# A change to a kernel

A Trainium2 kernel in Tile. Each change is traced through the code before it is run; then its result is given, and at the end why.

## The inputs

From the reference program:

~~~python
D_MODEL = 2048
BATCH = 1
SEQ = 256
DEPTH = 2
N_MEM = 256
NUM_MIXERS = 2
N_A = (DEPTH + 1) // 2
N_B = DEPTH // 2
MIX_WIDTH = (3 * D_MODEL) // 4
XA_HEADS = 4
XA_WIDTH = D_MODEL - MIX_WIDTH
XA_DIM = XA_WIDTH // XA_HEADS
HGRN_HEAD_DIM = 128
HGRN_HEADS = MIX_WIDTH // HGRN_HEAD_DIM
GLA_HEADS = 4
GLA_KEY_WIDTH = MIX_WIDTH // 2
GLA_DK = GLA_KEY_WIDTH // GLA_HEADS
GLA_DV = MIX_WIDTH // GLA_HEADS
GLA_GATE_RANK = 16
GLA_GATE_NORMALIZER = 16.0
CHUNK = 64
D_FF = ((8 * D_MODEL // 3 + 255) // 256) * 256
EPS = 1e-6
HGRN_IN = 4 * MIX_WIDTH + XA_WIDTH
GLA_IN = 2 * GLA_KEY_WIDTH + 2 * MIX_WIDTH + GLA_GATE_RANK + XA_WIDTH
kernel_name = "hgrn2_gla_interleaved_memxattn_trunk"
_drawn_inputs = setup_inputs
def setup_inputs(seed: int = 0) -> dict:
    key = jax.random.key(seed)
    ks = jax.random.split(key, 20)
    f32 = jnp.float32
    def nrm(k, shape, scale):
        return jax.random.normal(k, shape, f32) * scale
    def gain(k, shape):
        return 1.0 + 0.02 * jax.random.normal(k, shape, f32)
    return {
        "x": jax.random.normal(ks[0], (BATCH, SEQ, D_MODEL), f32),
        "mem": jax.random.normal(ks[1], (BATCH, N_MEM, D_MODEL), f32),
        "norm_mix": gain(ks[2], (DEPTH, D_MODEL)),
        "norm_ffn": gain(ks[3], (DEPTH, D_MODEL)),
        "norm_mem": gain(ks[4], (D_MODEL,)),
        "norm_final": gain(ks[5], (D_MODEL,)),
        "hgrn_w_in": nrm(ks[6], (N_A, D_MODEL, HGRN_IN), D_MODEL ** -0.5),
        "hgrn_lb_logits": nrm(ks[7], (N_A, MIX_WIDTH), 0.5),
        "hgrn_onorm": gain(ks[8], (N_A, HGRN_HEAD_DIM)),
        "gla_w_in": nrm(ks[9], (N_B, D_MODEL, GLA_IN), D_MODEL ** -0.5),
        "gla_w_gk": nrm(ks[10], (N_B, GLA_GATE_RANK, GLA_KEY_WIDTH), GLA_GATE_RANK ** -0.5),
        "gla_b_gk": nrm(ks[11], (N_B, GLA_KEY_WIDTH), 0.01),
        "gla_onorm": gain(ks[12], (N_B, GLA_DV)),
        "w_mem_kv": nrm(ks[13], (DEPTH, D_MODEL, 2 * XA_WIDTH), D_MODEL ** -0.5),
        "w_out": nrm(ks[14], (DEPTH, D_MODEL, D_MODEL), D_MODEL ** -0.5),
        "w_gate_up": nrm(ks[15], (DEPTH, D_MODEL, 2 * D_FF), D_MODEL ** -0.5),
        "w_down": nrm(ks[16], (DEPTH, D_FF, D_MODEL), D_FF ** -0.5),
    }
def setup_inputs(seed=0):
    import zlib
    import numpy as np
    out = dict(_drawn_inputs(seed))
    spreads = {}
    factors = {'norm_ffn': 2.727,
     'norm_mem': 8.0,
     'norm_final': 7.528,
     'hgrn_onorm': 4.132,
     'gla_b_gk': 25.355,
     'gla_onorm': 40.937}
    for name, (base, spread) in spreads.items():
        noise = np.random.default_rng([zlib.crc32(name.encode()), seed]).standard_normal(out[name].shape)
        drawn = base * np.exp(spread * noise) if base else spread * noise
        out[name] = __import__('jax').numpy.asarray(drawn.astype(out[name].dtype))
    for name, factor in factors.items():
        out[name] = (out[name] * factor).astype(out[name].dtype)
    return out
~~~

## The kernel

This version passes the check below. Parts that the changes do not touch are left out, as marked.

~~~python
from contextlib import ExitStack
import numpy as np
import concourse.bass as bass
import concourse.tile as tile
from concourse import mybir
from concourse._compat import with_exitstack
F32 = mybir.dt.float32
F32R = mybir.dt.float32r
BF16 = mybir.dt.bfloat16
U8 = mybir.dt.uint8
AF = mybir.ActivationFunctionType
ALU = mybir.AluOpType
AX = mybir.AxisListType
P = 128
T = 256
NT = T // P
D = 2048
KT = D // P
NQ = KT // 4
MIX = 1536
XA = 512
XH = 4
DFF = 5632
GR = 16
DK = 192
DV = 384
EPS = 1e-6
LEVELS = (1, 2, 4, 8, 16, 32, 64)
@with_exitstack
def trunk_kernel(ctx: ExitStack, tc: tile.TileContext, x, mem, norm_mix, norm_ffn, norm_mem,
# ... lines 31 to 33 left out
    const = ctx.enter_context(tc.tile_pool(name="const", bufs=1))
    wts = ctx.enter_context(tc.tile_pool(name="wts", bufs=1))
    away = ctx.enter_context(tc.tile_pool(name="away", bufs=1, space=bass.MemoryType.DRAM))
    opp = ctx.enter_context(tc.tile_pool(name="opp", bufs=8))
    work = ctx.enter_context(tc.tile_pool(name="work", bufs=1))
    small = ctx.enter_context(tc.tile_pool(name="small", bufs=4))
    psum = ctx.enter_context(tc.tile_pool(name="psum", bufs=8, space=bass.MemoryType.PSUM))
    def bank(name):
        return psum.tile([P, 512], F32, tag="bank", name=name)
    mm_ps = aux_ps = bank
    ident = const.tile([P, P], F32, name="ident")
# ... lines 45 to 47 left out
    for q, tg in enumerate(("F", "K", "Q", "sc")):
        mtok.append(work.tile([P, NT, 512], F32, tag=tg, name=f"mtok{q}"))
    def load_mem(q):
        nc.sync.dma_start(out=mtok[q], in_=mem_v[:, :, q * 512:(q + 1) * 512])
    load_mem(0)
    mrow = work.tile([P, P], F32, tag="T", name="mrow")
    nc.gpsimd.memset(mrow, 0.0)
    nc.sync.dma_start(out=mrow[0:KT, :], in_=norm_mem.rearrange("(k p) -> k p", p=P))
    prow = work.tile([P, P], F32, tag="scx", name="prow")
    nc.gpsimd.memset(prow, 0.0)
    h = const.tile([P, NT, D], F32, name="h")
    mask = const.tile([P, len(LEVELS) + 1, 64], U8, name="mask")
    mhalf = const.tile([P, 32], F32, name="mhalf")
    nc.vector.memset(mhalf, -0.5)
    gm = const.tile([P, KT], F32, name="gm")
# ... lines 63 to 65 left out
    pv = const.tile([P, P], F32, name="pv")
# ... lines 67 to 72 left out
    lbt = const.tile([P, 4, 12], F32, name="lbt")
    lb = lbt[:, 2, :]
    oml = lbt[:, 3, :]
    def load_x(i):
        x_v = x[0].rearrange("(t p) d -> p t d", p=P)
        nc.sync.dma_start(out=h[:, :, i * 512:(i + 1) * 512], in_=x_v[:, :, i * 512:(i + 1) * 512])
    def load_params():
# ... lines 80 to 86 left out
        for r0, src in rows:
            nc.sync.dma_start(out=prow[r0:r0 + src.shape[0], :], in_=src)
        bgk = gla_b_gk[0].rearrange("(h c) -> h c", c=DK)
        nc.sync.dma_start(out=prow[77:81, :], in_=bgk[:, 0:P])
        nc.sync.dma_start(out=prow[81:85, 0:DK - P], in_=bgk[:, P:DK])
        maskf = work.tile([P, len(LEVELS) + 1, 64], F32, tag="Q", name="maskf")
        nc.sync.dma_start(out=maskf, in_=c_mask)
# ... lines 94 to 106 left out
        def __init__(self, engine):
            self.engine = engine
        def __getattr__(self, name):
            func = getattr(self.engine, name)
            def issue(*args, **kwargs):
                ins = func(*args, **kwargs)
                if Engine.kept:
                    tc.keep_in_program_order(ins)
                return ins
            return issue
    pe, ve, ac = Engine(nc.tensor), Engine(nc.vector), Engine(nc.scalar)
    waiting = []
    def due(key, work):
        waiting.append((key, len(waiting), work))
        waiting.sort(key=lambda w: w[0])
    def mark(key):
        while waiting and waiting[0][0] <= key:
            waiting.pop(0)[2]()
    def rstd(ss, n, dim, name):
        v = small.tile([P, 8], F32, tag="rv", name=f"{name}_v")
        r = small.tile([P, 8], F32, tag="rr", name=f"{name}_r")
        ve.tensor_scalar(out=v[:, 0:n], in0=ss, scalar1=1.0 / dim, scalar2=EPS, op0=ALU.mult, op1=ALU.add)
        nc.gpsimd.tensor_tensor(out=r[:, 0:n], in0=v[:, 0:n], in1=mhalf[:, 0:n], op=ALU.pow)
        return r
    def square_sum(src, acc, name):
        junk = work.tile([P, 512], BF16, tag="junk", name=f"junk_{name}")
        ac.activation(out=junk[:, 0:src.shape[1]], in_=src, func=AF.Square, accum_out=acc)
    class Quad:
        def __init__(self, tag, name):
            self.h = opp.tile([P, 4, T], F32R, tag=tag, name=f"{name}h")
            self.l = opp.tile([P, 4, T], F32R, tag=tag, name=f"{name}l")
        def x(self, k, t):
            return self.h[:, k, t * P:(t + 1) * P], self.l[:, k, t * P:(t + 1) * P]
        def put(self, k, n, ps, gain=None):
            ho = self.h[:, k:k + n, :].rearrange("p k t -> p (k t)")
            lo = self.l[:, k:k + n, :].rearrange("p k t -> p (k t)")
            if gain is None:
                ac.activation(out=ho, in_=ps, func=AF.Copy)
                ve.tensor_tensor(out=lo, in0=ps, in1=ho.bitcast(F32), op=ALU.subtract)
            else:
                ac.activation(out=ho, in_=ps, func=AF.Copy, scale=gain)
                ve.scalar_tensor_tensor(out=lo, in0=ps, scalar=gain, in1=ho.bitcast(F32),
                                               op0=ALU.mult, op1=ALU.subtract)
    def transposes(srcs, name):
        ps = aux_ps(name)
        turns(ps, [src(t) for src in srcs for t in range(NT)])
        return ps
    def turns(ps, srcs):
        for i, src in enumerate(srcs):
            pe.matmul(ps[:, i * P:(i + 1) * P], src, ident, start=i == 0, stop=i == len(srcs) - 1,
                             is_transpose=True, skip_group_check=True)
    def make_quad(quad, src, gains, same=False):
        for j in range(2):
            ps = transposes([lambda t, k=2 * j + i: src(k, t) for i in range(2)], f"tp_{quad.h.name}{j}")
            if gains is None or same:
                quad.put(2 * j, 2, ps, gains(0) if gains else None)
            else:
                for i in range(2):
                    quad.put(2 * j + i, 1, ps[:, i * T:(i + 1) * T], gains(2 * j + i))
        return quad
    pending = []
    def later(*pieces):
        pending.extend(pieces)
    def step():
        if pending:
            piece = pending.pop(0)
            if piece:
                piece()
    def flush():
        while pending:
            step()
    n_w = [0]
    def side(shape, name):
        return wts.tile(shape, F32, tag="parts", name=name, bufs=6)
    def new_raw():
        i = n_w[0]
        n_w[0] += 1
        return i, wts.tile([P, 4, 512], F32, tag="raw", name=f"raw{i}", bufs=3)
    def split(src, name, by=2):
        n, m = src.shape[1:]
        if n == 1:
            both = wts.tile([P, 2, 1, 512], F32R, tag="part", name=f"parts{name}", bufs=2)
        else:
            both = wts.tile([P, 2, 2, 512], F32R, tag="parts", name=f"parts{name}", bufs=6)
        for k in range(0, n, by):
            j = min(k + by, n)
            ac.copy(out=both[:, 0, k:j, 0:m], in_=src[:, k:j, :])
            ve.tensor_tensor(out=both[:, 1, k:j, 0:m], in0=src[:, k:j, :],
                                    in1=both[:, 0, k:j, 0:m].bitcast(F32), op=ALU.subtract)
        return [(both[:, 0, k, 0:m], both[:, 1, k, 0:m]) for k in range(n)]
    def weights(w, k0, nk, c0, n):
        i, raw = new_raw()
        m = 1 if i == 0 else nk
        for j in range(0, nk, m):
            nc.sync.dma_start(out=raw[:, j:j + m, 0:n],
                              in_=w[(k0 + j) * P:(k0 + j + m) * P, c0:c0 + n].rearrange("(k p) c -> p k c", p=P))
        return [p for k in range(0, nk, 2) for p in split(raw[:, k:k + 2, 0:n], f"{i}_{k}", 1 if i == 0 else 2)]
    def project(quads, order, w, c0, n, name, parts=None, prep=None, by_tile=None, onto=None, key=None):
        parts = parts or [(0, n)]
        ps = [[mm_ps(f"{name}_{i}_{t}") for t in range(NT)] for i in range(len(parts))]
        if by_tile is None:
            groups = [([qi], range(NT)) for qi in range(len(order))]
        else:
            groups = [(range(len(order)), [t]) for t in range(NT)]
        got = {}
        for qis, ts in groups:
            for qi in qis:
# ... lines 214 to 216 left out
                if qi not in got:
                    got[qi] = weights(w, 4 * q, 4, c0, n)
                    if key is not None:
                        mark(key + qi)
                    if onto and qi == 0:
                        for t in range(NT):
                            ac.copy(out=ps[0][t], in_=onto(t))
                for k, (hi, lo) in enumerate(got[qi]):
                    if key is None and (k == 2 or (k == 0 and qi > 0)):
                        step()
                    first = qi == 0 and k == 0 and not onto
                    last = qi == len(order) - 1 and k == 3
                    for t in ts:
                        xh, xl = quads[q].x(k, t)
                        for i, (o, m) in enumerate(parts):
                            acc = ps[i][t][:, 0:m]
                            free = dict(skip_group_check=True) if onto else {}
                            pe.matmul(acc, xh, hi[:, o:o + m], start=first, stop=False, **free)
                            pe.matmul(acc, xh, lo[:, o:o + m], start=False, stop=False, **free)
                            pe.matmul(acc, xl, hi[:, o:o + m], start=False, stop=last, **free)
            if by_tile is not None:
                by_tile(ts[0], ps[0][ts[0]])
        return ps if len(parts) > 1 else ps[0]
    PAIRS = "SSOSSOSB"
    HOMES = (("hq", "hq"),) * 4 + (("F", "K"), ("T", "sc"), ("Q", None), ("v", "gate"))
    FACTORS = {"S": ("x10", "x00", "x01", "x11", "s", "d0", "u", "z"), "O": ("x10", "x00", "x01", "x11", "d0", "d1"),
               "B": ("x10", "x00", "x01", "x11", "s", "d0", "u", "z", "d1")}
    class Forms:
        def __init__(self, p, name):
# ... lines 246 to 249 left out
            if tl is None:
                both = work.tile([P, 2, n, P], F32R, tag=th, name=f"{name}hl")
                self.h, self.l = both[:, 0], both[:, 1]
            else:
                pool = opp if th == "hq" else work
                self.h = pool.tile([P, n, P], F32R, tag=th, name=f"{name}h")
                self.l = pool.tile([P, n, P], F32R, tag=tl, name=f"{name}l")
            self.name = name
        def get(self, name):
            i = self.names.index(name)
            return self.h[:, i, :], self.l[:, i, :]
        def put(self, ps, gains):
            g = work.tile([P, 8, P], F32, tag="stg", name=f"{self.name}g", bufs=2)
            for k in range(2):
                ac.activation(out=g[:, 2 * k:2 * k + 2, :], in_=ps[:, 2 * k * P:(2 * k + 2) * P].rearrange(
                    "p (a t) -> p a t", t=P), func=AF.Copy, scale=gains[k])
            tt = ve.tensor_tensor
            def parts(i, j, n):
                ac.copy(out=self.h[:, i:i + n, :], in_=g[:, j:j + n, :])
                tt(out=self.l[:, i:i + n, :], in0=g[:, j:j + n, :], in1=self.h[:, i:i + n, :].bitcast(F32), op=ALU.subtract)
# ... lines 270 to 282 left out
    TIMES = {"S": (1,) * 7, "O": (0, 2, 2, 2, 2, 0, 0), "H": (0, 2, 2, 2, 1, 0, 1)}
    def load_pair(raw, w, p, c0, c1, n):
        for j, c in ((slice(0, 4, 3), c0), (slice(1, 3), c1)):
            nc.sync.dma_start(out=raw[:, j, 0:n],
                              in_=w[2 * p * P:(2 * p + 2) * P, c:c + n].rearrange("(k p) c -> p k c", p=P))
    def seven(i, raw, between=None):
        n = raw.shape[2]
        tt = ve.tensor_tensor
# ... lines 291 to 300 left out
    class Pair:
        MORE = ("s", "d0", "u", "z")
        def __init__(self, name, more):
            self.main = opp.tile([P, 2, 4, P], F32R, tag="hq", name=f"{name}x")
            self.more = opp.tile([P, 2, 4, P], F32R, tag="tq", name=f"{name}m") if more else None
            self.name = name
        def x(self, k, t):
            return self.main[:, 0, 2 * k + t, :], self.main[:, 1, 2 * k + t, :]
        def get(self, name):
            if name in self.MORE:
                i = self.MORE.index(name)
                return self.more[:, 0, i, :], self.more[:, 1, i, :]
            return self.x(int(name[2]), int(name[1]))
        def put(self, ps, gains):
            v = ps.rearrange("p (a t) -> p a t", t=P)
            if self.more is None:
                for k in range(2):
                    a = slice(2 * k, 2 * k + 2)
                    ac.activation(out=self.main[:, 0, a, :], in_=v[:, a, :], func=AF.Copy, scale=gains[k])
                    ve.scalar_tensor_tensor(out=self.main[:, 1, a, :], in0=v[:, a, :], scalar=gains[k],
                                                   in1=self.main[:, 0, a, :].bitcast(F32), op0=ALU.mult, op1=ALU.subtract)
                return
            g = work.tile([P, 8, P], F32, tag="stg", name=f"{self.name}g", bufs=2)
            for k in range(2):
                a = slice(2 * k, 2 * k + 2)
                ac.activation(out=g[:, a, :], in_=v[:, a, :], func=AF.Copy, scale=gains[k])
            tt = ve.tensor_tensor
            ve.scalar_tensor_tensor(out=g[:, 4, :], in0=g[:, 1, :], scalar=-1.0, in1=g[:, 3, :],
# ... lines 329 to 335 left out
    class Pairs:
        def __init__(self, a, b):
            self.pairs = a, b
        def x(self, k, t):
            return self.pairs[k // 2].x(k % 2, t)
    def project_two(pairs, plan, w, c0, c1, n, name, give, view=lambda ps: ps):
        ps, out = {}, []
        sevens, plains = iter(range(len(PAIRS))), iter(range(plan.count("S"), len(PAIRS)))
        left = {b: plan.count("S") * (b < 8) + 2 * plan.count("-") * (b in (2, 3, 4, 8)) for b in range(1, 9)}
        def product(b, left_factor, right):
            first = b not in ps
            if first:
                ps[b] = bank(f"{name}p{b}")
            left[b] -= 1
            (xh, xl), (hi, lo) = left_factor, right
            acc = ps[b][:, 0:n]
            pe.matmul(acc, xh, hi, start=first, stop=False)
            pe.matmul(acc, xh, lo, start=False, stop=False)
            pe.matmul(acc, xl, hi, start=False, stop=left[b] == 0)
        def add(to, b, other):
            ve.tensor_tensor(out=to, in0=view(ps[b][:, 0:n]), in1=other, op=ALU.add)
        def early():
            l, r = give()
            out.extend((l(0), l(1), r(0), r(1)))
            s0, s1, e1, e0 = out
            ac.copy(out=s0, in_=view(ps[1][:, 0:n]))
            add(e1, 6, s0)
            add(s1, 7, e1)
            add(e0, 5, s1)
            add(e1, 5, e1)
        for at, kind in enumerate(plan):
            i, raw = new_raw()
            if kind == "S":
                p = next(sevens)
                load_pair(raw, w, p, c0, c1, n)
                todo = seven(i, raw[:, :, 0:n])
                last = at == plan.rindex("S")
                for b in (1, 6, 7, 5, 2, 4, 3) if last else (3, 2, 1, 5, 7, 6, 4):
                    product(b, pairs[p].get(todo[b][0]), todo[b][1])
                if last and at == len(plan) - 1:
                    early()
                elif len(pending) > MANY:
                    step()
                continue
            p = next(plains)
            load_pair(raw, w, p, c0, c1, n)
            b00, b01 = split(raw[:, 0:2, 0:n], f"{i}a")
            b11, b10 = split(raw[:, 2:4, 0:n], f"{i}b")
            if at > 0 and at == plan.rindex("S") + 1:
                early()
            for k, (lf, rt) in enumerate(((b00, b01), (b10, b11))):
                step()
                for b, t, right_factor in ((2, 0, lf), (4, 1, lf), (8, 1, rt), (3, 0, rt)):
                    if b == 8 and len(pending) > MANY:
                        step()
                    product(b, pairs[p].x(k, t), right_factor)
        for to, b in zip(out, (2, 4, 3, 8)):
            add(to, b, to)
    def project_halves(forms, kinds, w, c0, c1, name, key, keep):
        left = {b: sum(TIMES[kind][b - 1] for kind in kinds) for b in range(1, 8)}
        ps = {}
        def product(b, left_factor, right):
            first = b not in ps
            if first:
                ps[b] = bank(f"{name}p{b}")
            left[b] -= 1
            (xh, xl), (hi, lo) = left_factor, right
            pe.matmul(ps[b], xh, hi, start=first, stop=False)
            pe.matmul(ps[b], xh, lo, start=False, stop=False)
            pe.matmul(ps[b], xl, hi, start=False, stop=left[b] == 0)
        for p, kind in enumerate(kinds):
# ... lines 407 to 411 left out
            if kind == "S":
                todo = seven(i, raw, lambda: mark(key + p))
                for b in (1, 2, 6, 7, 5, 4, 3) if last else (1, 3, 2, 5, 7, 6, 4):
                    product(b, x(todo[b][0]), todo[b][1])
            else:
                b00, b01 = split(raw[:, 0:2, :], f"{i}a")
                mark(key + p)
                b11, b10 = split(raw[:, 2:4, :], f"{i}b")
                todo = [[(2, "x00", b00), (5, "x10", b01), (4, "x10", b00), (3, "d0", b01)]]
                if kind == "O":
                    todo.append([(2, "x01", b10), (5, "x11", b11), (4, "x11", b10), (3, "d1", b11)])
                else:
                    ve.tensor_tensor(out=raw[:, 3, :], in0=raw[:, 3, :], in1=raw[:, 2, :], op=ALU.subtract)
                    e1, = split(raw[:, 3:4, :], f"{i}c")
                    todo.append([(2, "x01", b10), (3, "x01", b11), (7, "x11", b11), (4, "x11", e1)])
                todo = [m for ms in zip(*todo) for m in ms] if last else todo[0] + todo[1]
                for b, f, right in todo:
                    product(b, x(f), right)
            step()
        return ps
    SEVEN = 3
    MANY = 12
    def h_quad(hq, q, gain, ss, name, queue=later, sevens=SEVEN):
        for t in range(NT):
            square_sum(h[:, t, q * 512:(q + 1) * 512], ss[:, t, q:q + 1], f"{name}{q}{t}")
        def turn():
            both = []
            for p in (2 * q, 2 * q + 1):
                both.append(Pair(f"{name}{p}", p < sevens))
                ps = transposes([lambda t, c=(2 * p + k) * P: h[:, t, c:c + P] for k in range(2)], f"tp_{name}{p}")
                both[-1].put(ps, [gain[:, 2 * p + k:2 * p + k + 1] for k in range(2)])
            hq[q] = Pairs(*both)
            hq.setdefault("pairs", {}).update({2 * q: both[0], 2 * q + 1: both[1]})
        queue(turn)
    def h_forms(forms, n, gain, ss, name):
        for t in range(NT):
            square_sum(h[:, t, n * 512:(n + 1) * 512], ss[:, t, n:n + 1], f"{name}{n}{t}")
        def turn(p):
            forms[p] = Forms(p, f"{name}{p}")
            ps = aux_ps(f"tp_{name}{p}")
            turns(ps, [h[:, t, (2 * p + k) * P:(2 * p + k + 1) * P] for t, k in ((1, 0), (0, 0), (0, 1), (1, 1))])
            forms[p].put(ps, [gain[:, 2 * p + k:2 * p + k + 1] for k in range(2)])
        later(lambda: turn(2 * n), lambda: turn(2 * n + 1))
    def h_scale(ss, name):
        red = small.tile([P, NT], F32, tag="hred", name=f"{name}_red")
        ve.reduce_sum(out=red, in_=ss, axis=AX.X)
        return rstd(red, NT, D, name)
    def new_ss(name):
        return small.tile([P, NT, NQ], F32, tag="hss", name=name)
    def add_h(ps, c0, n):
        for t in range(NT):
            hs = h[:, t, c0:c0 + n]
            ve.tensor_tensor(out=hs, in0=ps[t][:, 0:n], in1=hs, op=ALU.add)
    memq = []
    def prep_mem(q):
        if q > 0:
            load_mem(q)
        memq.append(make_quad(Quad("tq", f"mem{q}"), lambda k, t: mtok[q][:, t, k * P:(k + 1) * P],
                              lambda k: g_mem[:, 4 * q + k:4 * q + k + 1]))
    def mem_scale():
        mss = small.tile([P, NT, 4], F32, tag="mss", name="mss", bufs=1)
        for q in range(NQ):
            for t in range(NT):
                square_sum(mtok[q][:, t, :], mss[:, t, q:q + 1], f"m{q}{t}")
        mred = small.tile([P, NT], F32, tag="mred", name="mred", bufs=1)
        ve.reduce_sum(out=mred, in_=mss, axis=AX.X)
        return rstd(mred, NT, D, "rm")
    kT, vm = [], []
    for l in range(2):
        kv = side([P, 2, XH * T], f"kv{l}")
        kT.append(kv[:, 0, :].rearrange("p (h t) -> p h t", t=T))
        vm.append(kv[:, 1, :].rearrange("p (m c) -> p m c", c=XA))
        ps = project(memq, range(NQ), w_mem_kv[l], 0, XA, f"mk{l}", prep=prep_mem if l == 0 else None)
        if l == 0:
            rm = mem_scale()
        ks = work.tile([P, NT, XA], F32, tag="stg", name=f"ks{l}", bufs=2)
        for t in range(NT):
            ac.activation(out=ks[:, t, :], in_=ps[t], func=AF.Copy, scale=rm[:, t:t + 1])
        def turn_keys(l=l, ks=ks):
            for j in range(2):
                tp = transposes([lambda t, c=2 * j + i: ks[:, t, c * P:(c + 1) * P] for i in range(2)], f"tk{l}{j}")
                ve.tensor_copy(kT[l][:, 2 * j:2 * j + 2, :].rearrange("p h t -> p (h t)"), tp)
        later(turn_keys)
        ps = project(memq, range(NQ), w_mem_kv[l], XA, XA, f"mv{l}", prep=load_x if l == 0 else None)
        if l == 0:
            load_params()
            hq, ss, first_turns = {}, new_ss("ss_x"), []
            for q in range(NQ):
                h_quad(hq, q, g_mix[0], ss, "hx", later if q > 1 else first_turns.append)
        for t in range(NT):
            ac.activation(out=vm[l][:, t, :], in_=ps[t], func=AF.Copy, scale=rm[:, t:t + 1])
    kv_out = away.tile([P, 2, XH * T], F32, name="kv_out")
    later(lambda: nc.scalar.dma_start(out=kv_out, in_=kv))
    def attention(l, ps, r, yq):
        xs = work.tile([P, NT, XA], F32, tag="stg", name=f"xs{l}", bufs=2)
        for t in range(NT):
            for c0, src in ps[t]:
                ac.activation(out=xs[:, t, c0:c0 + src.shape[1]], in_=src, func=AF.Copy, scale=r[:, t:t + 1])
        scale = float(P) ** -0.5
        st = {}
        def turn_queries():
            st["xT"] = xT = work.tile([P, XH, T], F32, tag="Q", name=f"xT{l}")
            for j in range(2):
                tp = transposes([lambda t, c=2 * j + i: xs[:, t, c * P:(c + 1) * P] for i in range(2)], f"tx{l}{j}")
                ve.tensor_copy(xT[:, 2 * j:2 * j + 2, :].rearrange("p h t -> p (h t)"), tp)
        def softmax(t):
            xT = st["xT"]
            prob = st["prob", t] = work.tile([P, XH, T], F32, tag="FK"[t], name=f"prob{l}{t}")
            mx, nb, sm, rs = [small.tile([P, XH], F32, tag=tg, name=f"{tg}{l}{t}") for tg in ("mx", "nb", "sm", "rs")]
            for j in range(2):
# ... lines 522 to 527 left out
                ve.tensor_scalar(out=nb[:, 2 * j:2 * j + 2], in0=mx[:, 2 * j:2 * j + 2],
                                        scalar1=-scale, scalar2=None, op0=ALU.mult)
                for i in range(2):
                    c = 2 * j + i
# ... lines 532 to 534 left out
            for c in range(XH):
                ve.tensor_scalar(out=prob[:, c, :], in0=prob[:, c, :],
                                        scalar1=rs[:, c:c + 1], scalar2=None, op0=ALU.mult)
        def turn_probs(m):
            pT = st["pT", m] = work.tile([P, XH, T], F32, tag=("T", "sc")[m], name=f"pT{l}{m}")
            for j in range(2):
                tp = transposes([lambda t, c=2 * j + i: st["prob", t][:, c, m * P:(m + 1) * P] for i in range(2)],
                                f"ap{l}{m}{j}")
                ve.tensor_copy(pT[:, 2 * j:2 * j + 2, :].rearrange("p h t -> p (h t)"), tp)
        def mix():
            quad = yq[3] = Quad("tq", f"y{l}_3")
            for j in range(2):
                op = aux_ps(f"ao{l}{j}")
                for i in range(2):
                    c = 2 * j + i
                    for m in range(2):
                        pe.matmul(op[:, i * T:(i + 1) * T], vm[l][:, m, c * P:(c + 1) * P],
                                         st["pT", m][:, c, :], start=m == 0, stop=m == 1)
                quad.put(2 * j, 2, op)
        later(turn_queries, None, lambda: softmax(0), lambda: softmax(1), None,
              lambda: turn_probs(0), lambda: turn_probs(1), mix)
    def decays(st, F, name):
        n = F.shape[1]
        tots = work.tile([P, n * T], F32, tag="T", name=f"T{name}")
        st["T"] = {1: F.rearrange("p n t -> p (n t)")}
        at = 0
        for m in LEVELS[:-1]:
            tv = st["T"][m].rearrange("p (b o) -> p b o", o=2)
            nb = n * T // (2 * m)
            st["T"][2 * m] = tots[:, at:at + nb]
            ve.tensor_tensor(out=st["T"][2 * m], in0=tv[:, :, 0], in1=tv[:, :, 1], op=ALU.mult)
            at += nb
    def put_queries(st, Q, n0, n, ps, scale):
        v = ps.rearrange("p (n c o) -> p n c o", n=n, o=2)
        qv = Q[:, 0, n0:n0 + n, :].rearrange("p n (c o) -> p n c o", o=2)
        t2 = st["T"][2].rearrange("p (n c) -> p n c", c=T // 2)[:, n0:n0 + n, :]
        ac.activation(out=qv[:, :, :, 0], in_=v[:, :, :, 0], func=AF.Copy, scale=scale)
        for i in range(n):
            ac.activation(out=Q[:, 1, n0 + i, :].rearrange("p (b o m) -> p b o m", o=2, m=2)[:, :, 1, :],
                                 in_=v[:, i, :, 1].rearrange("p (b m) -> p b m", m=2), func=AF.Copy, scale=scale)
        ve.scalar_tensor_tensor(out=qv[:, :, :, 1], in0=v[:, :, :, 1], scalar=scale, in1=t2,
                                       op0=ALU.mult, op1=ALU.mult)
    def gated_scores(st, heads, name):
        nh = len(heads)
        ng = NT * nh
        def place(at, cols, i, ps, m):
            rows, n = ps.shape[0], at.shape[1]
            nb = 64 // m
            ve.copy_predicated(
                out=at[0:rows].rearrange("p g (b o m) -> p g b o m", o=2, m=m)[:, :, :, cols, :],
                mask=mask[0:rows, i, :].rearrange("p (b m) -> p b m", m=m).unsqueeze(1).broadcast_to([rows, n, nb, m]),
                data=ps.rearrange("p g (b m) -> p g b m", m=m))
        def grow(m):
            Q, K = st["Q"], st["K"]
            nb = K.shape[1] * T // (2 * m)
            tv = st["T"][m].rearrange("p (b o) -> p b o", o=2)
            qv = Q[:, 0, :, :].rearrange("p n (b o m) -> p (n b) o m", o=2, m=m)[:, :, 1 if m > 1 else 0, :]
            kv = K.rearrange("p n (b o m) -> p (n b) o m", o=2, m=m)[:, :, 0, :]
            ve.tensor_tensor(out=qv, in0=qv, in1=tv[:, :, 0].unsqueeze(2).broadcast_to([P, nb, m]), op=ALU.mult)
            ve.tensor_tensor(out=kv, in0=kv, in1=tv[:, :, 1].unsqueeze(2).broadcast_to([P, nb, m]), op=ALU.mult)
        def score(ps, f, t, q, i, parts, n=P):
            pe.matmul(ps[0:n], st["K"][:, f, t * P:t * P + n], q, start=i == 0, stop=i == len(parts) - 1)
        def even_diagonal():
            sc = st["sc"] = work.tile([P, ng, P], F32, tag="sc", name=f"sc{name}")
            nc.gpsimd.memset(sc, 0.0)
            ps = aux_ps(f"sd{name}").rearrange("p (g c) -> p g c", c=64)
            for t in range(NT):
                for a, parts in enumerate(heads):
                    for i, f in enumerate(parts):
                        q = st["Q"][:, 0, f, t * P:(t + 1) * P].rearrange("p (c o) -> p c o", o=2)[:, :, 0]
                        score(ps[:, t * nh + a, :], f, t, q, i, parts)
            place(sc, 0, 0, ps[:, 0:ng, :], 1)
            grow(1)
        def pairs():
            sc = st["sc"]
            for t in range(NT):
                ps = aux_ps(f"sp{name}{t}").rearrange("p (g x c) -> p g x c", x=2, c=64)
                for a, parts in enumerate(heads):
                    for i, f in enumerate(parts):
                        q = st["Q"][:, :, f, t * P:(t + 1) * P].rearrange("p x (b o m) -> p x b o m", o=2, m=2)[:, :, :, 1, :]
                        score(ps[:, a, :, :].rearrange("p x (b m) -> p x b m", m=2), f, t, q, i, parts)
                place(sc[:, t * nh:(t + 1) * nh, :], 1, 1, ps[:, 0:nh, 1, :], 1)
                place(sc[:, t * nh:(t + 1) * nh, :], 1, 2, ps[:, 0:nh, 0, :], 2)
            grow(2)
        def level(li):
            m = LEVELS[li]
            keys = max(P - m, 96)
            ps = aux_ps(f"sl{name}{m}").rearrange("p (g c) -> p g c", c=64)
            for t in range(NT):
                for a, parts in enumerate(heads):
                    for i, f in enumerate(parts):
                        q = st["Q"][:, 0, f, t * P:(t + 1) * P].rearrange("p (b o m) -> p b o m", o=2, m=m)[:, :, 1, :]
                        score(ps[:, t * nh + a, :].rearrange("p (b m) -> p b m", m=m), f, t, q, i, parts, keys)
            place(st["sc"], 1, 1 + li, ps[0:keys, 0:ng, :], m)
            grow(m)
        def across():
            scx = st["scx"] = work.tile([P, nh, P], F32, tag="scx", name=f"scx{name}")
            px = aux_ps(f"px{name}")
            for a, parts in enumerate(heads):
                for i, f in enumerate(parts):
                    score(px[:, a * P:(a + 1) * P], f, 0, st["Q"][:, 0, f, P:T], i, parts)
            ac.copy(out=scx.rearrange("p a t -> p (a t)"), in_=px[:, 0:nh * P])
        return [even_diagonal, None, pairs, None, lambda: level(2), lambda: level(3), None, lambda: level(4),
                lambda: level(5), None, lambda: level(6), across]
    def readout(st, a, nh, t, v, ops):
        sc, scx = st["sc"], st["scx"]
        if t == 0:
            pe.matmul(ops, sc[:, a, :], v(0), start=True, stop=True)
        else:
            pe.matmul(ops, scx[:, a, :], v(0), start=True, stop=False)
            pe.matmul(ops, sc[:, nh + a, :], v(1), start=False, stop=True)
    def hgrn_group(w, g, hq, r, yq):
        st = {}
        def stages(plan, *what):
            dst = []
            def give():
                for c0, name, func in what:
                    tag, bufs = ("stg", 2) if name in "fq" else (name, 1)
                    dst.append(work.tile([P, NT, 512], F32, tag=tag, name=f"{name}s{g}", bufs=bufs))
                return [lambda t, d=d: d[:, t, :] for d in dst]
            (ca, na, fa), (cb, nb, fb) = what
            project_two(hq["pairs"], plan, w, ca + 512 * g, cb + 512 * g, 512, f"h{na}{g}", give)
            for d, (c0, name, func) in zip(dst, what):
                for t in range(NT):
                    ac.activation(out=d[:, t, :], in_=d[:, t, :], func=func, scale=r[:, t:t + 1])
            return dst
        def turn_f():
            F = work.tile([P, 4, T], F32, tag="F", name=f"F{g}")
            K = st["K"] = work.tile([P, 4, T], F32, tag="K", name=f"K{g}")
            for j in range(2):
                tp = transposes([lambda t, c=2 * j + i: fs[:, t, c * P:(c + 1) * P] for i in range(2)], f"tf{g}{j}")
                for i in range(2):
                    c = 2 * j + i
                    ve.tensor_scalar(out=F[:, c, :], in0=tp[:, i * T:(i + 1) * T],
                                            scalar1=oml[:, 4 * g + c:4 * g + c + 1],
                                            scalar2=lb[:, 4 * g + c:4 * g + c + 1], op0=ALU.mult, op1=ALU.add)
            ve.tensor_scalar(out=K, in0=F, scalar1=-1.0, scalar2=1.0, op0=ALU.mult, op1=ALU.add)
            decays(st, F, f"h{g}")
        def turn_q():
            Q = st["Q"] = work.tile([P, 2, 4, T], F32, tag="Q", name=f"Q{g}")
            for j in range(2):
                tp = transposes([lambda t, c=2 * j + i: qs[:, t, c * P:(c + 1) * P] for i in range(2)], f"tq{g}{j}")
                put_queries(st, Q, 2 * j, 2, tp, 1.0)
        def read():
            for t in range(NT):
                po = aux_ps(f"po{g}{t}")
                for a in range(4):
                    readout(st, a, 4, t, lambda s: v[:, s, a * P:(a + 1) * P], po[:, a * P:(a + 1) * P])
                ss = small.tile([P, 4], F32, tag="oss", name=f"oss{g}{t}")
                for a in range(4):
                    square_sum(po[:, a * P:(a + 1) * P], ss[:, a:a + 1], f"o{g}{t}{a}")
                ro = rstd(ss, 4, P, f"ro{g}{t}")
                for a in range(4):
                    c = slice(a * P, (a + 1) * P)
                    ve.scalar_tensor_tensor(out=gate[:, t, c], in0=po[:, c], scalar=ro[:, a:a + 1],
                                                   in1=gate[:, t, c], op0=ALU.mult, op1=ALU.mult)
        def turn_y():
            yq[g] = make_quad(Quad("tq", f"y0_{g}"), lambda k, t: gate[:, t, k * P:(k + 1) * P], lambda k: g_ho, same=True)
        fs, qs = stages("----SSS-", (MIX, "f", AF.Sigmoid), (0, "q", AF.Silu))
        later(None, None, turn_f, turn_q, None, *gated_scores(st, [[0], [1], [2], [3]], f"h{g}"))
        v, gate = stages("----SSS-" if g < 2 else "----SS--", (2 * MIX, "v", AF.Copy), (3 * MIX, "gate", AF.Silu))
        later(None, None, read, None, turn_y)
    def hgrn(hq, r, yq):
        w = hgrn_w_in[0]
        later(*first_turns)
        ps = project(hq, (2, 3, 0, 1), w, 4 * MIX, XA, "hx")
        attention(0, [[(0, ps[t])] for t in range(NT)], r, yq)
        for g in range(3):
            hgrn_group(w, g, hq, r, yq)
    def gla_pair(w, pr, dec, decay, hq, r, yq):
        kw = MIX // 2
        st = {}
        def turn_k():
            decays(st, dec[pr], f"g{pr}")
            K = st["K"] = work.tile([P, 4, T], F32, tag="K", name=f"GK{pr}")
            for j in range(2):
                tp = transposes([lambda t, i=i: ks[:, t, j, i * P:(i + 1) * P] for i in range(2)], f"tgk{pr}{j}")
                ac.copy(out=K[:, 2 * j:2 * j + 2, :].rearrange("p h t -> p (h t)"), in_=tp)
        def turn_q():
            Q = st["Q"] = work.tile([P, 2, 4, T], F32, tag="Q", name=f"GQ{pr}")
            for j in range(2):
                tp = transposes([lambda t, i=i: qs[:, t, j, i * P:(i + 1) * P] for i in range(2)], f"tgq{pr}{j}")
                put_queries(st, Q, 2 * j, 2, tp, float(DK) ** -0.5)
        def read(a):
            hd = 2 * pr + a
            for t in range(NT):
                po = aux_ps(f"gpo{hd}{t}")
                readout(st, a, 2, t, lambda s: v[a][:, s, :], po[:, 0:DV])
                ss = small.tile([P, 4], F32, tag="oss", name=f"goss{hd}{t}")
                square_sum(po[:, 0:DV], ss[:, 0:1], f"go{hd}{t}")
                ro = rstd(ss[:, 0:1], 1, DV, f"gro{hd}{t}")
                ve.scalar_tensor_tensor(out=gate[a][:, t, :], in0=po[:, 0:DV], scalar=ro[:, 0:1],
                                               in1=gate[a][:, t, :], op0=ALU.mult, op1=ALU.mult)
        def turn_y(a):
            hd = 2 * pr + a
            for i in range(3):
                f = 3 * hd + i
                q, k = divmod(f, 4)
                if k == 0:
                    yq[q] = Quad("tq", f"y1_{q}")
                tp = transposes([lambda t: gate[a][:, t, i * P:(i + 1) * P]], f"ty1_{f}")
                yq[q].put(k, 1, tp[:, 0:T], g_go[:, i:i + 1])
        dst = []
        def give():
            for name in "kq":
                dst.append(work.tile([P, NT, 2, T], F32, tag="stg", name=f"gs{name}{pr}", bufs=2))
                nc.gpsimd.memset(dst[-1][:, :, :, DK:T], 0.0)
            return [lambda t, d=d: d[:, t, :, 0:DK] for d in dst]
        project_two(hq["pairs"], "-----SS-", w, kw + pr * 2 * DK, pr * 2 * DK, 2 * DK, f"gk{pr}", give,
                    lambda ps: ps.rearrange("p (a c) -> p a c", c=DK))
        for d in dst:
            for t in range(NT):
                ac.activation(out=d[:, t, :, 0:DK], in_=d[:, t, :, 0:DK], func=AF.Copy, scale=r[:, t:t + 1])
        ks, qs = dst
        scores = gated_scores(st, [[0, 1], [2, 3]], f"g{pr}")
        if pr == 0:
            scores[5:5] = [lambda: decay(1), None]
        later(None, None, turn_k, turn_q, None, *scores)
        gate, v = [], []
        for a in range(2):
            def give():
                for dst, tag in ((gate, "gate"), (v, "v")):
                    dst.append(work.tile([P, NT, DV], F32, tag=tag, name=f"g{tag}{pr}{a}"))
                return [lambda t, d=d[a]: d[:, t, :] for d in (gate, v)]
            project_two(hq["pairs"], "------S-" if a == 0 else "-----SS-", w, 2 * kw + MIX + (2 * pr + a) * DV, 2 * kw + (2 * pr + a) * DV, DV,
                        f"gg{pr}{a}", give)
            for dst, func in ((gate[a], AF.Silu), (v[a], AF.Copy)):
                for t in range(NT):
                    ac.activation(out=dst[:, t, :], in_=dst[:, t, :], func=func, scale=r[:, t:t + 1])
            later(None, None, lambda a=a: read(a), None, lambda a=a: turn_y(a))
    def gla(hq, r, yq):
        w = gla_w_in[0]
        half = (GR + XA) // 2
        kv = side([P, 2, XH * T], "kv")
        nc.scalar.dma_start(out=kv, in_=kv_out)
        kT[1] = kv[:, 0, :].rearrange("p (h t) -> p h t", t=T)
        vm[1] = kv[:, 1, :].rearrange("p (m c) -> p m c", c=XA)
        gk = side([P, 6, T], "gk")
        wgk = gk[:, 0:4, :]
        nc.gpsimd.memset(wgk, 0.0)
        nc.sync.dma_start(out=wgk[0:GR, :, 0:DK], in_=gla_w_gk[0].rearrange("r (h c) -> r h c", c=DK))
        psx = [project(hq, range(NQ), w, 3 * MIX + i * half, half, f"gx{i}") for i in range(2)]
        low = gk[:, 4, :].rearrange("p (t c) -> p t c", c=P)
        nc.gpsimd.memset(low, 0.0)
        for t in range(NT):
            ac.activation(out=low[:, t, 0:GR], in_=psx[0][t][:, 0:GR], func=AF.Copy, scale=r[:, t:t + 1])
        lowT = gk[:, 5, :]
        dec = {}
        def turn_low():
            tp = transposes([lambda t: low[:, t, :]], "tlow")
            ve.tensor_copy(lowT, tp[:, 0:T])
        def decay(pr):
            F = dec[pr] = work.tile([P, 4, T], F32, tag="F", name=f"GF{pr}")
            ab = work.tile([P, 4, T], F32, tag="stg", name=f"ab{pr}", bufs=2)
            for a in range(2):
                hd = 2 * pr + a
                zp = aux_ps(f"zp{hd}")
                for j in range(2):
                    pe.matmul(zp[:, j * T:(j + 1) * T], wgk[:, hd, j * P:(j + 1) * P], lowT,
                                     start=True, stop=True)
                for j in range(2):
                    zs = zp[:, j * T:(j + 1) * T]
                    bz = b_gk[j][:, hd:hd + 1]
                    ac.activation(out=ab[:, 2 * a + j, :], in_=zs, func=AF.Abs, bias=bz)
                    ve.tensor_scalar(out=F[:, 2 * a + j, :], in0=zs, scalar1=bz, scalar2=0.0,
                                            op0=ALU.add, op1=ALU.min)
            abf = ab.rearrange("p n t -> p (n t)")
            Ff = F.rearrange("p n t -> p (n t)")
            ac.activation(out=abf, in_=abf, func=AF.Exp, scale=-1.0)
            ac.activation(out=abf, in_=abf, func=AF.Ln, bias=1.0)
            ve.tensor_tensor(out=Ff, in0=Ff, in1=abf, op=ALU.subtract)
            ac.activation(out=Ff, in_=Ff, func=AF.Exp, scale=1.0 / 16.0)
        attention(1, [[(0, psx[0][t][:, GR:half]), (half - GR, psx[1][t][:, 0:half])] for t in range(NT)], r, yq)
        later(turn_low, lambda: decay(0))
        for pr in range(2):
            gla_pair(w, pr, dec, decay, hq, r, yq)
    PARTS = ((0,), (1, 2), (3, 4), (5, 6), (7, 8), (9, 10))
    KINDS = ("SHOSHOSO", "HHOSSOSO", "SHOSSOSO", "SSOSSOHS", "SSOSSOSS")
    WHEN = (dict(sums=101, gate=101, turn=((102, 103), (104, 105)), back=(13, 101)),
            dict(sums=10, gate=12, turn=((12, 100), (12, 100)), back=(100, 101)),
            dict(sums=10, gate=12, turn=((12, 101), (12, 101)), back=(100, 101)),
            dict(sums=10, gate=11, turn=((13, 101), (13, 101)), back=(13, 101)))
    def ffn(l, forms, r, after, tail=None):
        sq = {}
        def up_block(b):
            ps = project_halves(forms, KINDS[min(b, 4)], w_gate_up[l], 512 * b, DFF + 512 * b, f"f{l}_{b}_",
                                100 * b, 0 if b else 3)
            when = WHEN[min(b, 3)]
            got = {}
            def sums():
                got["e"] = e = work.tile([P, NT, 512], F32, tag="stg", name=f"e{l}_{b}", bufs=2)
                got["s"] = s = work.tile([P, NT, 512], F32, tag="stg", name=f"s{l}_{b}", bufs=2)
                e0, e1, s0, s1 = e[:, 0, :], e[:, 1, :], s[:, 0, :], s[:, 1, :]
                ac.copy(out=e0, in_=ps[1])
                for out, p, q in ((s0, 2, e0), (e1, 6, e0), (s1, 7, e1), (e1, 5, e1), (e0, 5, s1),
                                  (s1, 4, s1), (e1, 3, e1)):
                    ve.tensor_tensor(out=out, in0=ps[p], in1=q, op=ALU.add)
            def gate():
                e, s = got["e"], got["s"]
                for t in range(NT):
                    ac.activation(out=s[:, t, :], in_=s[:, t, :], func=AF.Silu, scale=r[:, t:t + 1])
                for t in range(NT):
                    ve.scalar_tensor_tensor(out=s[:, t, :], in0=e[:, 1 - t, :], scalar=r[:, t:t + 1], in1=s[:, t, :],
                                            op0=ALU.mult, op1=ALU.mult)
            def turn(j):
                if j == 0:
                    sq[b] = Quad("tq", f"s{l}_{b}")
                got[j] = transposes([lambda t, c=(2 * j + i) * P: got["s"][:, t, c:c + P] for i in range(2)],
                                    f"tp_{sq[b].h.name}{j}")
            due(100 * b + when["sums"], sums)
            due(100 * b + when["gate"], gate)
            for j, (k0, k1) in enumerate(when["turn"]):
                due(100 * b + k0, lambda j=j: turn(j))
                due(100 * b + k1, lambda j=j: sq[b].put(2 * j, 2, got[j]))
        def down(i, n, key, back):
            if i == len(PARTS) - 1:
                if n == NQ - 1 and tail:
                    flush()
                    project(sq, PARTS[i], w_down[l], 512 * n, 512, f"fd{l}_{i}_{n}", by_tile=tail)
                    return
                ps = project(sq, PARTS[i], w_down[l], 512 * n, 512, f"fd{l}_{i}_{n}")
                add_h(ps, 512 * n, 512)
                after(n)
                return
            hs = h[:, :, 512 * n:512 * n + 512]
            ps = project(sq, PARTS[i], w_down[l], 512 * n, 512, f"fd{l}_{i}_{n}", onto=lambda t: hs[:, t, :], key=key)
            def give_back():
                for t in range(NT):
                    ac.copy(out=hs[:, t, :], in_=ps[t])
            due(back, give_back)
        todo = []
        for b in range(DFF // 512):
            up_block(b)
            todo += [(i, n) for i, part in enumerate(PARTS) if part[-1] == b - 1 for n in range(NQ)]
            for j in range(2):
# ... lines 870 to 873 left out
        for n in range(NQ):
            down(len(PARTS) - 1, n, None, None)
    flush()
    r = h_scale(ss, "rx")
    for l in range(2):
        yq = {}
        (hgrn if l == 0 else gla)(hq, r, yq)
        hq2, ss2 = {}, new_ss(f"ss_f{l}")
        for n in range(NQ):
# ... lines 883 to 887 left out
        if l == 0:
            hq = {}
            ffn(0, hq2, r2, lambda n: h_quad(hq, n, g_mix[1], ss, "hm1_", sevens=2))
            r = h_scale(ss, "rm1")
        else:
            gf = []
            def close(n, t):
                hs = h[:, t, n * 512:(n + 1) * 512]
                square_sum(hs, ss[:, t, n:n + 1], f"fin{n}{t}")
                if n < NQ - 1:
                    ve.tensor_tensor(out=hs, in0=hs, in1=gf[-1][:, n % 2 * 512:(n % 2 + 1) * 512], op=ALU.mult)
            def last(n):
                if n % 2 == 0:
                    gf.append(work.tile([P, 1024], F32, tag="stg", name=f"gf{n}", bufs=2))
                    nc.scalar.dma_start(out=gf[-1], in_=norm_final[n * 512:n * 512 + 1024].partition_broadcast(P))
                for t in range(NT):
                    close(n, t)
            out_v = out[0].rearrange("(t p) d -> p t d", p=P)
            def tail(t, ps):
# ... lines 907 to 909 left out
                red = small.tile([P, NT], F32, tag="hred", name=f"fin_red{t}")
                ve.reduce_sum(out=red[:, 0:1], in_=ss[:, t, :], axis=AX.X)
                r = rstd(red[:, 0:1], 1, D, f"rfin{t}")
                for c0, c1 in ((0, 512), (1024, 1536), (512, 1024), (1536, D)):
                    hs = h[:, t, c0:c1]
                    if c0 == 1024:
                        ac.activation(out=hs, in_=hs, func=AF.Copy, scale=r[:, 0:1])
                    elif c1 < D:
                        ve.tensor_scalar(out=hs, in0=hs, scalar1=r[:, 0:1], scalar2=None, op0=ALU.mult)
                    else:
                        ve.scalar_tensor_tensor(out=hs, in0=hs, scalar=r[:, 0:1], in1=gf[-1][:, 512:1024],
                                                       op0=ALU.mult, op1=ALU.mult)
                    (nc.scalar if c0 >= 1024 else nc.sync).dma_start(out=out_v[:, t, c0:c1], in_=hs)
            ffn(1, hq2, r2, last, tail)
_INS = ['x', 'mem', 'norm_mix', 'norm_ffn', 'norm_mem', 'norm_final', 'hgrn_w_in', 'hgrn_lb_logits',
        'hgrn_onorm', 'gla_w_in', 'gla_w_gk', 'gla_b_gk', 'gla_onorm', 'w_mem_kv', 'w_out',
        'w_gate_up', 'w_down']
_OUTS = [((1, T, D), 'float32')]
def _constants():
    ident = np.eye(P, dtype=np.float32)
    mask = np.zeros((P, len(LEVELS) + 1, 64), np.float32)
    for c in range(64):
        mask[2 * c, 0, c] = 1
        mask[2 * c:2 * c + 2, 1, c] = 1
        for i, m in enumerate(LEVELS[1:]):
            b = c // m
            mask[2 * b * m:(2 * b + 1) * m, 2 + i, c] = 1
    return {'ident': ident, 'mask': mask}
def kernel(**inputs):
# ... lines 939 to 943 left out
    for name, a in {**given, **_constants()}.items():
        arrays[f"in_{name}_dram"] = a
        args.append(nc.dram_tensor(f"in_{name}_dram", a.shape, mybir.dt.from_np(a.dtype), kind="ExternalInput").ap())
    for i, (shape, dtype) in enumerate(_OUTS):
        dt = mybir.dt.from_np(np.dtype(dtype))
        args.append(nc.dram_tensor(f"out_{i}_dram", shape, dt, kind="ExternalOutput").ap())
# ... lines 950 to 954 left out
~~~

## The check

Each version is built for the chip and then run in the instruction-level simulator with its race detector on. The run must end, and the outputs must be finite and agree with the reference within bounds. A version can fail by a data race, a semaphore race, a deadlock, NaN or inf, wrong values, a read of memory that it has not written, or a refusal by the build. The simulator fills memory that was never written with NaN and refuses most reads of bytes that still belong to an earlier tile. Tile gives a tile its slot at its first write; tiles of one tag take their slots in the order in which the code first writes them, while other ready work may be reordered; a deadlock over slots is found when the kernel is built.

## Change 1, to the kernel above

~~~diff
--- before.py
+++ after.py
@@ -692,7 +692,7 @@
             yq[g] = make_quad(Quad("tq", f"y0_{g}"), lambda k, t: gate[:, t, k * P:(k + 1) * P], lambda k: g_ho, same=True)
         fs, qs = stages("----SSS-", (MIX, "f", AF.Sigmoid), (0, "q", AF.Silu))
         later(None, None, turn_f, turn_q, None, *gated_scores(st, [[0], [1], [2], [3]], f"h{g}"))
-        v, gate = stages("----SSS-" if g < 2 else "----SS--", (2 * MIX, "v", AF.Copy), (3 * MIX, "gate", AF.Silu))
+        v, gate = stages("----SSS-" if g < 2 else "-----SS-", (2 * MIX, "v", AF.Copy), (3 * MIX, "gate", AF.Silu))
         later(None, None, read, None, turn_y)
     def hgrn(hq, r, yq):
         w = hgrn_w_in[0]
@@ -740,7 +740,7 @@
                 dst.append(work.tile([P, NT, 2, T], F32, tag="stg", name=f"gs{name}{pr}", bufs=2))
                 nc.gpsimd.memset(dst[-1][:, :, :, DK:T], 0.0)
             return [lambda t, d=d: d[:, t, :, 0:DK] for d in dst]
-        project_two(hq["pairs"], "-----SS-", w, kw + pr * 2 * DK, pr * 2 * DK, 2 * DK, f"gk{pr}", give,
+        project_two(hq["pairs"], "----S-S-", w, kw + pr * 2 * DK, pr * 2 * DK, 2 * DK, f"gk{pr}", give,
                     lambda ps: ps.rearrange("p (a c) -> p a c", c=DK))
         for d in dst:
             for t in range(NT):
@@ -756,7 +756,7 @@
                 for dst, tag in ((gate, "gate"), (v, "v")):
                     dst.append(work.tile([P, NT, DV], F32, tag=tag, name=f"g{tag}{pr}{a}"))
                 return [lambda t, d=d[a]: d[:, t, :] for d in (gate, v)]
-            project_two(hq["pairs"], "------S-" if a == 0 else "-----SS-", w, 2 * kw + MIX + (2 * pr + a) * DV, 2 * kw + (2 * pr + a) * DV, DV,
+            project_two(hq["pairs"], "-----SS-" if a == 0 else "----SS--", w, 2 * kw + MIX + (2 * pr + a) * DV, 2 * kw + (2 * pr + a) * DV, DV,
                         f"gg{pr}{a}", give)
             for dst, func in ((gate[a], AF.Silu), (v[a], AF.Copy)):
                 for t in range(NT):
~~~

### Trace

1. Hunk by hunk.
 - Hunk 1: third HGRN group, v/gate plan from "----SS--" to "-----SS-". It touches PSUM tag "bank" and tags "v" and "gate".
 - Hunk 2: GLA key/query plan from "-----SS-" to "----S-S-". It touches "bank" and "stg".
 - Hunk 3: GLA gate/value plans, a=0 from "------S-" to "-----SS-", a=1 from "-----SS-" to "----SS--". It touches the same banks and tags "gate" and "v".

2. Does every S find its extra forms? `sevens` yields pairs 0, 1, and `h_quad` builds `Pair(..., p < sevens)` with 3 in layer 0 and `sevens=2` in layer 1. Every new plan has two S entries, so only pairs 0 and 1 call `get("s")` and the like. `plains` starts at `plan.count("S")`=2 and serves six pairs, 2 to 7. All eight pairs are covered once, and nothing is None.

3. Do the accumulation counts hold? With two S and six "-", `left` is 2 for banks 1, 5, 6, 7; 14 for 2, 3, 4; 12 for 8. Each S gives one product to banks 1 to 7, each plain two to 2, 3, 4, 8. Every `stop` falls on the last product. The counts are unaffected by order.

4. Hunk 1 and the banks. Plains write keys 2, 4, 8, 3; an S adds 1, 5, 6, 7, making eight, against `bufs=8`. `step()` pieces need a bank of their own. At the third group the queue is 17 pieces (5 plus 12 scores), plus any leftovers. Two plain trips with the extra `len(pending) > MANY` steps bring 17 to 11, and after the fifth plain 5 remain. After the first S, `elif len(pending) > MANY` is false; position 6 is the other S; at position 7 `early()` precedes `step()` and reads banks 1, 6, 7, 5. No piece is issued with eight banks held.

5. Hunk 2, queue at entry for pr=0. After layer 0's ffn up to four `h_quad` turns are pending, and the two `psx` projects make 7 steps each, 14 in all, which empties them. Then `attention` queues 8 pieces: turn_queries, None, softmax 0, softmax 1, None, turn_probs 0, turn_probs 1, mix. `later(turn_low, lambda: decay(0))` makes ten. Left-out lines of `project` and `attention` do not change these printed counts.

6. Running "----S-S-". Positions 0 to 3 each call `step()` twice, and ten is under MANY, so eight pieces go, ending with mix. Position 4 is S: banks 3, 2, 1, 5, 7, 6, 4 are written, 8 already is, so all eight are live. Two pieces remain, so no step there. Position 5 is "-": the test `at == plan.rindex("S") + 1` is 5 == 7, false, so `early()` does not run. `step()` then pops turn_low, whose `transposes` takes `aux_ps`, a ninth bank. The second `step()` pops decay(0), which wants `zp` and a "stg" tile `ab`. The old plan spent these two at position 4, before its first S.

7. Could the scheduler let later products overtake and free a bank? The products at positions 5 and 6 do not need lowT, and whether `Engine.kept` pins order is left out. Suppose they overtake. A bank is released only after being read, and the first readers are in `early()`: `ac.copy(out=s0, in_=view(ps[1]...))`, with s0 in tag "stg" from `give()`. The code writes `ab`, also "stg", first, at position 5. Its first write reads `zp`, which needs lowT's tile and a bank. So gsk0's first write follows ab's, ab's waits for a bank, and every bank waits for gsk0 and gsq0. The final `add` calls for 2, 4, 3, 8 also write those tiles. The cycle closes with or without program order.

8. Hunk 3, briefly. S entries are adjacent, so `early()` runs before the next plain's `step()`. For a=0, the 19 pieces after the gk call (5 plus 14) fall under MANY by the third plain, so no step follows the first S. For a=1 the queue is shorter still. "gate" and "v" get their first write in `early()` as before.

9. Weighing: step 7 is certain on every schedule: eight banks held by gk0, with turn_low and decay(0) wanting more before anything can drain. Hunks 1 and 3 show no fault. The forecast is a deadlock over slots, expected to be found at the build.

Verdict before the run: it deadlocks (chance of passing: 4 in 100).

### Result

The version deadlocked.

~~~text
DeadlockException: Deadlock detected!
Tile scg1_11534 (needed by I-11535, InstMemset from kernel.py::599) is waiting for a slot of tag 'sc' of pool 'work' (bufs=1); all of that tag's slots are held by scg0_10397.
Tile tlow_10169 (needed by I-10170, InstMatmult from kernel.py::112) is waiting for a slot of tag 'bank' of pool 'psum' (bufs=8); all of that tag's slots are held by gk0p1_10141, gk0p2_9900, gk0p3_9912, gk0p4_9904, gk0p5_10145, gk0p6_10153, gk0p7_10149, gk0p8_9908.
Tile parts234b_10435 (needed by I-10436, InstTensorCopy from kernel.py::112) is waiting for a slot of tag 'parts' of pool 'wts' (bufs=6); all of that tag's slots are held by gk_9587, parts232a_10309, parts232b_10312, parts233a_10385, parts233b_10388, parts234a_10432.
Tile raw237_10588 (needed by I-10589, InstDMACopy from kernel.py::286) is waiting for a slot of tag 'raw' of pool 'wts' (bufs=3); all of that tag's slots are held by raw234_10429, raw235_10478, raw236_10543.
If the tiles on a line above must be live at the same time, raise bufs= for their tag or give some of them another tag.
  line 950, in kernel: with tile.TileContext(nc) as tc:
~~~

## Trying a fix

Steps 6 and 7 hold: gk0p1 to gk0p8 fill all eight banks while tlow_10169 waits. One cure is for pair 0 to empty its ten pieces before any S. Step 8 misses a sibling: gg01 starts with nine pieces, so "----SS--" leaves turn_y(0) behind early(), which rewrites bufs=1 "gate".

~~~diff
--- before.py
+++ after.py
@@ -741,5 +741,5 @@
                 nc.gpsimd.memset(dst[-1][:, :, :, DK:T], 0.0)
             return [lambda t, d=d: d[:, t, :, 0:DK] for d in dst]
-        project_two(hq["pairs"], "----S-S-", w, kw + pr * 2 * DK, pr * 2 * DK, 2 * DK, f"gk{pr}", give,
+        project_two(hq["pairs"], "-----SS-" if pr == 0 else "----S-S-", w, kw + pr * 2 * DK, pr * 2 * DK, 2 * DK, f"gk{pr}", give,
                     lambda ps: ps.rearrange("p (a c) -> p a c", c=DK))
         for d in dst:
@@ -757,5 +757,5 @@
                     dst.append(work.tile([P, NT, DV], F32, tag=tag, name=f"g{tag}{pr}{a}"))
                 return [lambda t, d=d[a]: d[:, t, :] for d in (gate, v)]
-            project_two(hq["pairs"], "-----SS-" if a == 0 else "----SS--", w, 2 * kw + MIX + (2 * pr + a) * DV, 2 * kw + (2 * pr + a) * DV, DV,
+            project_two(hq["pairs"], "-----SS-" if a == 0 or pr == 0 else "----SS--", w, 2 * kw + MIX + (2 * pr + a) * DV, 2 * kw + (2 * pr + a) * DV, DV,
                         f"gg{pr}{a}", give)
             for dst, func in ((gate[a], AF.Silu), (v[a], AF.Copy)):
~~~

Five plains issue all ten pieces of gk0 and all nine of gg01 before an S. gk1 starts with five, empty before its split S entries; gg11 starts with eight, exactly the steps of four plains. The remaining risk is tag "tq": turn_y for head 2 opens a Quad before the last S releases both Pair.more tiles. The passing version has that order too, which makes a pass likely but not sure. Chance of passing: 77 in 100.

The patched version passed the check.

The pass confirms that the patched plans remove the bank deadlock. It does not test the `gg01` plan alone, so that second fault rests on the count; the patched version was not run on a chip. The patch cures the fault. It gives up "----S-S-" for the keys and queries of `pr == 0` and "----SS--" for `a == 1` there, and keeps the rest. The "tq" order named as a risk did no harm in this run.

## Why change 1 failed

The deciding rule is the stated one that tiles of one tag are first written in code order. `decay(0)` writes `ab`, tag "stg", ahead of the tiles of `early()` that drain the banks, so those banks cannot be freed first. Before the change, a fifth plain trip in "-----SS-" protected these lines.

The second fault, which no run showed alone, has a like rule: the last reader of a `bufs=1` tile must be issued before the tag's next first write, if that reader needs a bank that only the write can free.

On a chip. The build stops while the instructions are being ordered, so no program exists and nothing reaches a chip.

The trace in hindsight. The forecast was right, for the real cause, and steps 5 to 7 decided it.

Step 9 is false where it says "Hunks 1 and 3 show no fault": by the count, hunk 3 has one for `pr=0`. The first plan, `a=0`, takes the queue from 19 to 4, and five more make 9. Step 8 called the queue of `a=1` "shorter still" without counting it. No run tested this second cycle alone. The patched version gives that call ten steps before its first S, enough for all nine pieces. For `pr=1` the queue there is eight, which the eight steps of "----SS--" clear.

To carry over. When a plan string moves entries that open more PSUM banks, count the queued pieces left at each `step()` while all banks are held and before `early()` drains them. Count also whether the previous reader of a `bufs=1` tag that `early()` writes has already been issued.
